# Transformer block: two gated attention branches between two half-weight feed-forwards

A Trainium2 kernel in Tile, and a series of changes to it. Each change is traced through the code, then its result is given.

The kernel holds activations transposed, eight `h` tiles of 128 features by 512 tokens, and multiplies in split form: `wunit` and `split` make a rounded high part and a remainder, and `mm3` adds three products in PSUM. Two `ffn` calls enclose two attention branches of eight heads each, one of them restricted to 128 keys per query by `score` and `topk`. `weave` alternates an attention generator with a filler generator of projection units; each `proj` unit is eight steps, its `post` runs as the next unit begins, and `later` delays the head normalisation by `LAG` ticks. TensorE follows code order under `manual_schedule`, while work on other engines may be reordered once its data and slots are ready. Tiles share slots by tag (`tmp`, `raw`, `mm`, `s` and others), and tracked dependencies supply the semaphores.

## The inputs

The reference program's inputs, by name, type and shape:

~~~text
x: float32 [1, 512, 1024]
ffn1_norm: float32 [1, 1024]
ffn1_w_gu: float32 [1, 1024, 5632]
ffn1_w_down: float32 [1, 2816, 1024]
mix_norm: float32 [1, 1024]
w_in: float32 [1, 1024, 5444]
b_gate: float32 [1, 2048]
q_norm_dsa: float32 [1, 64]
k_norm_dsa: float32 [1, 64]
q_norm_moba: float32 [1, 64]
k_norm_moba: float32 [1, 64]
w_branch_dsa: float32 [1, 512, 1024]
w_branch_moba: float32 [1, 512, 1024]
w_out: float32 [1, 1024, 1024]
ffn2_norm: float32 [1, 1024]
ffn2_w_gu: float32 [1, 1024, 5632]
ffn2_w_down: float32 [1, 2816, 1024]
rel_bias: float32 [32, 16]
~~~

## The kernel

This version passes the check below.

~~~python
import math
from contextlib import ExitStack
import numpy as np
import concourse.bass as bass
import concourse.tile as tile
from concourse import mybir
from concourse._compat import with_exitstack
from concourse.masks import make_identity
F32 = mybir.dt.float32
F32R = mybir.dt.float32r
AF = mybir.ActivationFunctionType
ALU = mybir.AluOpType
P = 128
S = 512
D = 1024
F = 2816
DH = 64
NB = 32
TOPK = 128
EPS = 1e-6
BIG = 1e30
NQ = S // P
KD = D // P
NF = F // P
TMPS, RAWS = 9, 2
AHEAD_A, AHEAD_B, GATES, GATES_B = 14, 14, 7, 3
PIN = (0, 20, 28, 31)
LAG = 11
SPIN = 10
HURRY = 200
EVERY = 2
C_QA, C_KA, C_VA, C_QB, C_KB, C_VB, C_QI, C_KI, C_G = 0, 512, 1024, 1536, 2048, 2560, 3072, 3328, 3396
U_QA, U_KA, U_QB, U_KB, U_QI, U_KI, U_G = 0, 4, 8, 12, 16, 18, 19
NOSYNC = mybir.DependencyInfo(mybir.DependencyClass.NoSync, mybir.DependencyReason.DATA)
def f32(ap):
    return ap.bitcast(F32)
@with_exitstack
def block_kernel(ctx, tc, x, gains, wgu1, wd1, w_in, w_v, wb_a, wb_b, w_out, wgu2, wd2, rel_bias, onehot, out):
    nc = tc.nc
    def pool(name, bufs=1, **kw):
        return ctx.enter_context(tc.tile_pool(name=name, bufs=bufs, **kw))
    cp = pool("const")
    sb = pool("sb")
    ps = pool("ps", space=bass.MemoryType.PSUM)
    dr = pool("dr", space=bass.MemoryType.DRAM)
    uid = [0]
    group = {"kind": None, "ops": [], "load": None}
    def table_op(kind, *a, **k):
        def after(prior, make):
            op = make()
            for x in prior:
                tc.add_manual_dep(op.ins, x.ins.name, NOSYNC, reason="table set")
            return op
        if group["kind"] != kind:
            prior, group["kind"], group["ops"], group["load"] = group["ops"][-16:], kind, [], None
            group["load"] = after(prior, lambda: nc.scalar.preload_act_table_set(kind))
        op = after([group["load"]], lambda: nc.scalar.activation(*a, **k))
        group["ops"].append(op)
        return op
    def sigmoid(*a, **k):
        table_op("sigmoid_and_others", *a, AF.Sigmoid, **k)
    def log_exp(out, src, fn, **k):
        table_op("natural_log_exp_and_others", out, src, fn, **k)
    ctx.enter_context(tc.manual_schedule(engines={mybir.EngineType.PE}))
    def T(tag, bufs, shape=(P, S), dt=F32, p=sb):
        uid[0] += 1
        return p.tile(list(shape), dt, tag=tag, name=f"{tag}{uid[0]}", bufs=bufs)
    def tmp(dt=F32):
        return T("tmp", TMPS, (P, S), dt)
    def mmps():
        return T("mm", 3, p=ps)
    def sps():
        return T("s", 2, p=ps)
    def tps():
        return T("pt", 2, p=ps)
    def wtiles(n):
        return (T(t, b, (P, 1024), dt)[:, 0:n] for t, b, dt in (("raw", RAWS, F32), ("whi", 3, F32R), ("wlo", 3, F32R)))
    def wsplit(raw, hi, lo, eng=nc.gpsimd):
        nc.scalar.activation(hi, raw, AF.Copy)
        eng.tensor_sub(lo, raw, f32(hi))
    def wunit(src):
        raw, hi, lo = wtiles(src.shape[1])
        nc.sync.dma_start(raw, src)
        wsplit(raw, hi, lo)
        return tuple(a.rearrange("p (k c) -> p k c", c=P) for a in (hi, lo))
    def mm3(pt, wh, wl, xh, xl, start, stop):
        nc.tensor.matmul(pt, wh, xh, start=start, stop=False)
        nc.tensor.matmul(pt, wh, xl, start=False, stop=False)
        nc.tensor.matmul(pt, wl, xh, start=False, stop=stop)
    def run(gen):
        for _ in gen:
            pass
    def together(gens):
        for _ in zip(*gens):
            pass
        for g in gens:
            run(g)
    def mmk(pt, w, xs):
        wh, wl = w
        n = wh.shape[1]
        for k in range(n):
            mm3(pt, wh[:, k, :], wl[:, k, :], xs[k][0], xs[k][1], k == 0, k == n - 1)
            yield
    def pair_a():
        return T("a", 16, (P, S), F32R), T("a", 16, (P, S), F32R)
    def split(dst, src):
        hi, lo = dst
        nc.scalar.activation(hi, src, AF.Copy)
        nc.vector.tensor_sub(lo, src, f32(hi))
        return dst
    HALF = (slice(0, DH), slice(DH, P))
    ident = cp.tile([P, P], F32, name="ident")
    make_identity(nc, ident)
    onesd = cp.tile([P, P], F32, name="onesd")
    nc.gpsimd.memset(onesd, 1.0 / D)
    bd = cp.tile([P, P], F32R, name="bd")
    nc.gpsimd.memset(f32(bd), 0.0)
    nc.gpsimd.memset(f32(bd)[0:DH, 0:DH], 1.0 / DH)
    nc.gpsimd.memset(f32(bd)[DH:P, DH:P], 1.0 / DH)
    idle = tmp()[:, 0:P]
    nc.vector.memset(idle, 0.0)
    warm = T("o", 1, p=ps)
    for _ in range(SPIN):
        nc.tensor.matmul(warm[:, 0:P], idle, idle, start=True, stop=True)
    G_N1, G_MIX, G_N2, G_BG, G_QA, G_KA, G_QB, G_KB = 0, 8, 16, 24, 40, 41, 42, 43
    gT = cp.tile([P, 44], F32, name="gT")
    nc.scalar.dma_start(gT, gains)
    epst = cp.tile([P, 1], F32, name="epst")
    nc.gpsimd.memset(epst, EPS)
    gqk = cp.tile([P, 4], F32, name="gqk")
    for i, f in enumerate((0.0625, -0.5, 0.0625, -0.5)):
        nc.gpsimd.tensor_scalar(gqk[:, i:i + 1], gT[:, G_QA + i:G_QA + i + 1], f, None, op0=ALU.mult)
    def blocks(a):
        return a.rearrange("p (t c) -> p t c", c=P)
    def rev(a):
        o = a[:, P - 1:P]
        return bass.AP(o.tensor, o.offset, [list(o.ap[0]), [P, NQ], [-1, P]])
    def gcol(i):
        return gT[:, i:i + 1]
    h = [cp.tile([P, S], F32, name=f"h{c}") for c in range(KD)]
    def scaled(c, g0, src):
        xh = T("x", 16, (P, S), F32R)
        xl = T("x", 16, (P, S), F32R)
        g = gcol(g0 + c)
        nc.scalar.activation(xh, src, AF.Copy, scale=g)
        nc.vector.scalar_tensor_tensor(xl, src, g, f32(xh), op0=ALU.mult, op1=ALU.subtract)
        return xh, xl
    def squares(c, ssum):
        if c == 0:
            nc.scalar.activation(ssum, h[c], AF.Square)
        else:
            sq = tmp()
            nc.scalar.activation(sq, h[c], AF.Square)
            nc.vector.tensor_add(ssum, ssum, sq)
    def norm_tile(c, g0, ssum):
        x2 = scaled(c, g0, h[c])
        squares(c, ssum)
        return x2
    def rsqrt_parts(v):
        y, b = tmp(), tmp()
        log_exp(y, v, AF.Ln, bias=epst)
        log_exp(y, y, AF.Exp, scale=-0.5)
        nc.scalar.activation(b, y, AF.Square)
        nc.vector.scalar_tensor_tensor(b, v, EPS, b, op0=ALU.add, op1=ALU.mult)
        return y, b
    def norm_r(ssum):
        p = tps()
        nc.tensor.matmul(p, onesd, ssum, start=True, stop=True)
        y, b = rsqrt_parts(p)
        r = T("R", 1)
        nc.vector.tensor_scalar(y, y, -0.5, None, op0=ALU.mult)
        nc.vector.scalar_tensor_tensor(r, b, -3.0, y, op0=ALU.add, op1=ALU.mult)
        return r
    PARTS = ((0, 8), (8, 8), (16, 6))
    whole, halves = (slice(0, S),), (slice(0, S // 2), slice(S // 2, S))
    def ffn(xs, wgu, wd, after, lead, halves=whole):
        tiles = []
        begun = [0]
        def start():
            f = begun[0]
            if f < NF:
                begun[0] += 1
                for pt, u in ((mmps(), f), (sps(), NF + f)):
                    tiles.append((pt, mmk(pt, wunit(wgu[u]), xs)))
        r = lead(tiles, start, begun)
        for f0, nf in PARTS:
            acts = []
            for f in range(f0, f0 + nf):
                if begun[0] <= f:
                    start()
                if f in hooks:
                    hooks.pop(f)()
                (pg, gg), (pu, gu) = tiles.pop(0), tiles.pop(0)
                run(gg)
                run(gu)
                g1, s, u1 = tmp(), tmp(), tmp()
                nc.vector.tensor_mul(g1, pg, r)
                sigmoid(s, g1)
                nc.vector.tensor_mul(u1, pu, r)
                nc.vector.tensor_mul(g1, g1, s)
                nc.vector.tensor_mul(u1, g1, u1)
                acts.append(split(pair_a(), u1))
            last = f0 + nf == NF
            for c in range(KD):
                w = wunit(wd[c][:, f0 * P:(f0 + nf) * P])
                for b in halves if last and c == KD - 1 else whole:
                    pd = mmps()[:, b]
                    run(mmk(pd, w, [[a[:, b] for a in x] for x in acts]))
                    nc.vector.scalar_tensor_tensor(h[c][:, b], pd, 0.5, h[c][:, b], op0=ALU.mult, op1=ALU.add)
                    if last:
                        after(c, b)
    xs1 = []
    ss1 = T("os", 1)
    def lead1(tiles, start, begun):
        ws = []
        for k in range(KD):
            nc.sync.dma_start(h[k], x[k * P:(k + 1) * P, :])
            if k % 2 == 0:
                pieces = [a.rearrange("p (k u c) -> p k u c", k=2, c=P) for a in wtiles(1024)]
            raw, hi, lo = (a[:, k % 2] for a in pieces)
            for i in range(2):
                nc.sync.dma_start(raw[:, 2 * i:2 * i + 2],
                                  wgu1[i * NF:i * NF + 2, :, k * P:(k + 1) * P].rearrange("u p c -> p u c"))
            ws.append((raw, hi, lo))
        pts = [f() for f in (mmps, mmps, sps, sps)]
        for k, (raw, hi, lo) in enumerate(ws):
            wsplit(raw, hi, lo, nc.vector)
            xs1.append(scaled(k, G_N1, h[k]))
            squares(k, ss1)
            if k == KD - 1:
                r = norm_r(ss1)
            for u, pt in enumerate(pts):
                mm3(pt, hi[:, u], lo[:, u], *xs1[k], k == 0, k == KD - 1)
        for u in (0, 2, 1, 3):
            tiles.append((pts[u], ()))
        begun[0] = 2
        start()
        return r
    tab = cp.tile([NB + 1, 16], F32, name="tab")
    nc.gpsimd.memset(tab, BIG)
    fd = dr.tile([16, 640], F32, name="fd")
    ohs = []
    def load_tables():
        nc.sync.dma_start(tab[0:NB, :], rel_bias)
        for i in range(2):
            ohs.append(tmp()[0:NB + 1, 0:320])
            nc.sync.dma_start(ohs[i], onehot[:, i * 320:(i + 1) * 320])
        nc.scalar.activation(tab[0:NB, :], tab[0:NB, :], AF.Copy, scale=-1.0)
    def make_tables():
        for i in range(2):
            p = tps()
            nc.tensor.matmul(p[0:16, 0:320], tab, ohs[i], start=True, stop=True)
            frev = tmp()[0:16, 0:320]
            nc.vector.tensor_copy(frev, p[0:16, 0:320])
            nc.sync.dma_start(fd[:, i * 320:(i + 1) * 320], frev)
    hooks = {4: load_tables, 6: make_tables}
    def bias_tile(hd):
        t = T("bias", 2)
        f0 = fd[hd:hd + 1, 0:S]
        nc.sync.dma_start(t, bass.AP(f0.tensor, f0.offset, [[1, P], [1, S]]))
        return t
    us = []
    ss2 = T("os", 1)
    ffn(xs1, wgu1, wd1, lambda c, b: us.append(norm_tile(c, G_MIX, ss2)), lead1)
    steps = [0]
    late = []
    def later(n, fn):
        late.append((steps[0] + n, fn))
    def tick():
        steps[0] += 1
        for x in [x for x in late if x[0] <= steps[0]]:
            late.remove(x)
            x[1]()
    def flush():
        while late:
            late.pop(0)[1]()
    def unit(src, xs, post):
        p = mmps()
        for _ in mmk(p, wunit(src), xs):
            tick()
            yield
        post(p)
    def proj(u, post):
        return unit(w_in[u], us, post)
    def ki_post(p):
        kx = tmp()
        nc.vector.tensor_mul(kx, p, r2)
        for b in HALF:
            nc.scalar.activation(ki[0][b, :], kx[0:DH, :], AF.Copy)
        for b in HALF:
            nc.vector.tensor_sub(ki[1][b, :], kx[0:DH, :], f32(ki[0])[0:DH, :])
        wx = tmp()
        nc.scalar.activation(blocks(wx)[DH:DH + 4], rev(kx)[DH:DH + 4], AF.Copy, scale=0.5)
        def tok():
            p = tps()
            for t in range(NQ):
                nc.tensor.transpose(p[:, t * 4:(t + 1) * 4], wx[DH:DH + 4, t * P:(t + 1) * P],
                                    ident[DH:DH + 4, DH:DH + 4])
            nc.vector.tensor_copy(wtok.rearrange("p t c -> p (t c)"), p[:, 0:16])
        later(9, tok)
    def qi_post(p):
        qx = tmp()
        nc.vector.tensor_mul(blocks(qx), rev(p), rev(r2))
        for e, b in enumerate(HALF):
            q = T("a", 16, (P, S), F32R)
            nc.scalar.activation(q[b, :], qx[b, :], AF.Copy)
            nc.vector.tensor_sub(q[HALF[1 - e], :], qx[b, :], f32(q)[b, :])
            qi.append(q)
    def qk_post(p, gain, isq, dst):
        q1 = tmp()
        nc.vector.tensor_mul(q1, p, r2)
        sq = tmp()
        sh, sl = tmp(F32R), tmp(F32R)
        nc.scalar.activation(sh, q1, AF.Square)
        nc.gpsimd.tensor_mul(sq, q1, q1)
        nc.gpsimd.tensor_sub(sl, sq, f32(sh))
        def norm():
            p2 = mmps()
            nc.tensor.matmul(p2, bd, sh, start=True, stop=False)
            nc.tensor.matmul(p2, bd, sl, start=False, stop=True)
            y, b = rsqrt_parts(p2)
            nc.vector.scalar_tensor_tensor(b, b, -3.0, y, op0=ALU.add, op1=ALU.mult)
            t = T("q" if isq else "k", 2, (P, 2, S), F32R)
            if isq:
                nc.vector.tensor_mul(blocks(y), rev(q1), rev(b))
                low = t
            else:
                nc.vector.tensor_mul(y, q1, b)
                low = T("kl", 2, (P, S), F32R)
            for e, h1 in enumerate(HALF):
                h2 = HALF[1 - e]
                g = gain[h1]
                nc.scalar.activation(t[h1, e, :], y[h1, :], AF.Copy, scale=g)
                if not isq:
                    nc.scalar.activation(t[h2, e, :], y[h1, :], AF.Copy, scale=g)
                nc.vector.scalar_tensor_tensor(t[h2, e, :] if isq else low[h1, :], y[h1, :], g, f32(t)[h1, e, :],
                                               op0=ALU.mult, op1=ALU.subtract)
            dst.extend([t] if isq else [t, low])
        later(LAG, norm)
    def v_units(br, j, dsts, bank=mmps):
        vs = []
        def post(t, p):
            for e, v in enumerate(vs):
                src = p[:, e * P:(e + 1) * P].rearrange("p (e d) -> p e d", e=2)
                nc.scalar.activation(v[:, t, :, 0, :], src, AF.Copy, scale=r2T[:, t:t + 1])
                nc.vector.scalar_tensor_tensor(v[:, t, :, 1, :], src, r2T[:, t:t + 1], f32(v)[:, t, :, 0, :],
                                               op0=ALU.mult, op1=ALU.subtract)
        ws = [wunit(w_v[4 * br + 2 * j + i]) for i in range(2)]
        wh, wl = ([a.rearrange("p k c -> p (k c)").rearrange("p (k c) -> p k c", k=4)[:, k] for a in w for k in range(4)]
                  for w in zip(*ws))
        for t in range(NQ):
            if t % 2 == 0:
                p = bank()
            o = p[:, (t % 2) * 256:(t % 2 + 1) * 256]
            b = slice(t * P, (t + 1) * P)
            for k in range(KD):
                mm3(o, us[k][0][:, b], us[k][1][:, b], wh[k], wl[k], k == 0, k == KD - 1)
                if k % 2:
                    tick()
                    yield
            if t == 1:
                vs.extend(T("v", 3, (P, NQ, 2, 2, DH), F32R) for _ in dsts)
                for v, dst in zip(vs, dsts):
                    dst.append(v.rearrange("p t e s d -> p t e (s d)"))
            if t % 2:
                post(t - 1, p[:, 0:256])
                post(t, o)
    def qk_units(br, pr, q, k):
        u = (U_QA, U_QB)[br] + pr
        g = 2 * br
        return [proj(u, lambda p: qk_post(p, gqk[:, g:g + 1], True, q)),
                proj(u + 4, lambda p: qk_post(p, gqk[:, g + 1:g + 2], False, k))]
    ki = [T("a", 16, (P, S), F32R) for _ in range(2)]
    qi = []
    wtok = cp.tile([P, NQ, 4], F32, name="wtok")
    WOFF = (0, 0, 256, 640)
    work = cp.tile([P, 1152], F32, name="work")
    def score(qt, hd):
        W = P * (qt + 1)
        acc = work[:, WOFF[qt]:WOFF[qt] + W]
        b = HALF[hd % 2]
        q = qi[hd][:, qt * P:(qt + 1) * P]
        p = sps()
        nc.tensor.matmul(p[:, 0:W], q, ki[0][:, 0:W], start=True, stop=False)
        nc.tensor.matmul(p[:, 0:W], q[b], ki[1][b, 0:W], start=False, stop=True)
        rl = tmp()
        with tc.high_priority(HURRY):
            nc.scalar.activation(rl[:, 0:W], p[:, 0:W], AF.Relu, scale=0.125)
        wc = wtok[:, qt, hd:hd + 1]
        if hd == 0:
            nc.vector.tensor_scalar(acc, rl[:, 0:W], wc, None, op0=ALU.mult)
        else:
            nc.vector.scalar_tensor_tensor(acc, rl[:, 0:W], wc, acc, op0=ALU.mult, op1=ALU.add)
        if hd == 3:
            dg = acc[:, qt * P:W]
            nc.gpsimd.affine_select(out=dg, in_=dg, pattern=[[-1, P]], compare_op=ALU.is_ge, fill=-3e38,
                                    base=P - 1, channel_multiplier=-1)
    def topk(qt):
        W = P * (qt + 1)
        acc = work[:, WOFF[qt]:WOFF[qt] + W]
        for i in range(TOPK // 8):
            m8 = T("m8", 4, (P, 8))
            op = nc.vector.max(out=m8, in_=acc)
            if i == 0:
                tc.add_manual_dep(op.ins, sums[PIN[qt]].ins.name, NOSYNC, reason="after the attention's own steps")
            nc.vector.match_replace(out=acc, in_to_replace=m8, in_values=acc, imm_value=-2e38)
        nc.vector.tensor_scalar(acc, acc, -2e38, BIG, op0=ALU.not_equal, op1=ALU.mult)
    PTW = 1664
    pts = [[cp.tile([P, PTW], F32R, name=f"pt{i}{j}") for j in range(2)] for i in range(2)]
    for i in range(2):
        for j in range(2):
            nc.gpsimd.memset(f32(pts[i][j])[:, 1408:1536], 0.0)
    sums = {}
    def attention(br, pairs, outs, extra):
        sel = br == 0
        bias, prob, tms, osum = {}, {}, {}, {}
        def table(hd):
            if hd < 8:
                bias[hd] = bias_tile(br * 8 + hd)
        def rows(qt):
            return T(f"l{qt}", 1, (P, P * (qt + 1)))
        def masks(i):
            if sel and i < 32 and i % 4:
                hd, qt = divmod(i, 4)
                W = P * (qt + 1)
                tms[i] = rows(qt)
                nc.gpsimd.tensor_add(tms[i], bias[hd][:, S - W:S], work[:, WOFF[qt]:WOFF[qt] + W])
        def logits(i):
            if i >= 32:
                return
            hd, qt = divmod(i, 4)
            if qt == 0:
                table(hd + 1)
            e = hd % 2
            b = HALF[e]
            (q,), (k, kl), _ = pairs[hd // 2]
            W = P * (qt + 1)
            N = max(W, 256)
            p = sps()
            qb = q[:, e, qt * P:(qt + 1) * P]
            nc.tensor.matmul(p[:, 0:N], qb, k[:, e, 0:N], start=True, stop=False)
            nc.tensor.matmul(p[:, 0:N], qb[b], kl[b, 0:N], start=False, stop=True)
            masks(i + 1)
            pe = tms.pop(i) if i in tms else rows(qt)
            st = T("st", 8, (P, 4))
            with tc.high_priority(HURRY):
                sums[i] = nc.vector.tensor_tensor_reduce(
                    out=pe, in0=p[:, 0:W], in1=pe if sel and qt else bias[hd][:, S - W:S],
                    scale=1.0, scalar=3e38, op0=ALU.add, op1=ALU.min, accum_out=st[:, 0:1])
                log_exp(pe, pe, AF.Exp, bias=st[:, 0:1], scale=-1.0, accum_out=st[:, 1:2])
                nc.vector.reciprocal(st[:, 2:3], st[:, 1:2])
                nc.vector.tensor_scalar(pe, pe, st[:, 2:3], None, op0=ALU.mult)
            prob[i] = pe
        def turn(i):
            hd, qt = divmod(i, 4)
            pe = prob.pop(i)
            pp = tps()
            for kt in range(qt + 1):
                nc.tensor.transpose(pp[:, kt * P:(kt + 1) * P], pe[:, kt * P:(kt + 1) * P], ident)
            def dst(a):
                o = a[:, qt * P + P - 1:qt * P + P]
                return bass.AP(o.tensor, o.offset, [list(o.ap[0]), [384, qt + 1], [-1, P]])
            src = pp[:, 0:(qt + 1) * P].rearrange("p (k c) -> p k c", c=P)
            pth, ptl = pts[hd % 2]
            nc.scalar.activation(dst(pth), src, AF.Copy)
            nc.vector.tensor_sub(dst(ptl), src, dst(f32(pth)))
        def values(hd):
            e = hd % 2
            v = pairs[hd // 2][2][0]
            pth, ptl = pts[hd % 2]
            po = T("o", 1, p=ps)
            for kt in range(NQ):
                q0 = min(kt, 2) * P
                c = 384 * kt + q0
                nc.tensor.matmul(po[:, q0:S], v[:, kt, e, :], pth[:, c:c + S - q0], start=kt == 0, stop=False)
                nc.tensor.matmul(po[:, q0:S], v[:, kt, e, :], ptl[:, c:c + S - q0], start=False, stop=kt == NQ - 1)
            if e == 0:
                osum[0] = T("os", 1)
            ot = tmp()
            with tc.high_priority(HURRY):
                nc.scalar.activation(ot[0:DH, :], po[DH:P, :], AF.Copy)
                nc.vector.tensor_add(osum[0][e * DH:(e + 1) * DH, :], po[0:DH, :], ot[0:DH, :])
            if e == 1:
                outs.append(split(pair_a(), osum[0]))
        table(0)
        logits(0)
        yield 2
        logits(1)
        yield 1
        for i in range(32):
            logits(i + 2)
            yield 1
            turn(i)
            yield 1
            if i % 4 == 1 and i > 4:
                values(i // 4 - 1)
            if extra and i % EVERY == 0:
                extra.pop(0)()
            yield 1
        yield 3
        values(7)
    def weave(att, filler, ahead):
        for _ in range(ahead):
            next(filler, None)
        for n in att:
            for _ in range(n):
                next(filler, None)
    def chain(units):
        for u in units:
            yield from u
    open_q = {}
    def gate(gi, keep):
        def post(p):
            if gi in (3, 4):
                g1 = T("kl", 2)
            elif gi in (5, 6) and gi < GATES:
                g1 = open_q.setdefault(0, T("q", 2, (P, 2, S)) if gi == 5 else None)[:, gi - 5, :]
            else:
                g1 = tmp()
            nc.vector.tensor_mul(g1, p, r2)
            keep[gi] = g1
        return proj(U_G + gi, post)
    def branch(wb, c, o, post):
        return unit(wb[c], o, post)
    def opened(gi):
        g1 = gates.pop(gi)
        sigmoid(g1, g1, bias=gcol(G_BG + gi))
        return g1
    moba, dsa = ([([], [], []) for _ in range(4)] for _ in range(2))
    def qk(br, pr):
        return qk_units(br, pr, *(dsa, moba)[br][pr][0:2])
    def vv(br, j, **kw):
        return v_units(br, j, [a[2] for a in (dsa, moba)[br][2 * j:2 * j + 2]], **kw)
    ps3 = [mmps() for _ in range(2)]
    together([mmk(p, wunit(w_in[U_QB + 4 * i]), us) for i, p in enumerate(ps3)])
    v0 = vv(1, 0, bank=sps)
    next(v0)
    r2 = norm_r(ss2)
    for _ in range(6):
        next(v0)
    p = tps()
    for t in range(NQ):
        nc.tensor.transpose(p[:, t:t + 1], r2[0:1, t * P:(t + 1) * P], ident[0:1, 0:1])
    r2T = cp.tile([P, NQ], F32, name="r2T")
    nc.vector.tensor_copy(r2T, p[:, 0:NQ])
    qk_post(ps3[0], gqk[:, 2:3], True, moba[0][0])
    qk_post(ps3[1], gqk[:, 3:4], False, moba[0][1])
    run(v0)
    for u, post in ((U_KI, ki_post), (U_QI, qi_post), (U_QI + 1, qi_post)):
        run(proj(u, post))
    ob, oa = [], []
    extra = [lambda qt=qt, hd=hd: score(qt, hd) for qt in range(1, NQ) for hd in range(4)]
    gates = {}
    fill = chain(qk(1, 1) + qk(1, 2) + [vv(1, 1)] + qk(1, 3) + [gate(KD + c, gates) for c in range(GATES_B)]
                 + qk(0, 0) + [vv(0, 0)])
    weave(attention(1, moba, ob, extra), fill, AHEAD_B)
    run(fill)
    for qt in range(1, NQ):
        topk(qt)
    mixb = [T("a", 16) for _ in range(KD)]
    for c in range(KD):
        if c + GATES_B < KD:
            run(gate(KD + c + GATES_B, gates))
        g1 = opened(KD + c)
        run(branch(wb_b, c, ob, lambda p: nc.vector.tensor_mul(mixb[c], p, g1)))
    fill = chain(qk(0, 1) + qk(0, 2) + [vv(0, 1)] + qk(0, 3) + [gate(c, gates) for c in range(GATES)])
    weave(attention(0, dsa, oa, []), fill, AHEAD_A)
    run(fill)
    flush()
    mixed = []
    for c in range(KD):
        if c + GATES < KD:
            run(gate(c + GATES, gates))
        g1 = opened(c)
        ma = tmp()
        run(branch(wb_a, c, oa, lambda p: nc.vector.tensor_mul(ma, p, g1)))
        nc.vector.tensor_add(ma, ma, mixb[c])
        if c < 3:
            m = T("kqk"[c], 2, (P, 2, S), F32R)
            dst = m[:, 0, :], m[:, 1, :]
        else:
            dst = pair_a()
        mixed.append(split(dst, ma))
    ss3 = T("os", 1)
    xs2 = []
    def wout_post(c, p):
        nc.vector.tensor_add(h[c], p, h[c])
        xs2.append(norm_tile(c, G_N2, ss3))
    ps2 = [mmps() for _ in range(2)]
    together([mmk(p, wunit(w_out[c]), mixed) for c, p in enumerate(ps2)])
    for c, p in enumerate(ps2):
        wout_post(c, p)
    for c in range(2, KD):
        run(unit(w_out[c], mixed, lambda p: wout_post(c, p)))
    def lead2(tiles, start, begun):
        start()
        together([t[1] for t in tiles])
        start()
        next(tiles[2][1])
        return norm_r(ss3)
    def emit(c, b):
        nc.sync.dma_start(out[c * P:(c + 1) * P, b], h[c][:, b])
    ffn(xs2, wgu2, wd2, emit, lead2, halves)
def _onehot():
    i = np.arange(640)
    d = 511 - i
    df = np.maximum(d, 1).astype(np.float32)
    large = 16 + (np.log(df / np.float32(16)) / np.float32(math.log(8)) * np.float32(16)).astype(np.int32)
    b = np.where(d < 16, d, np.minimum(large, NB - 1))
    b = np.where(d < 0, NB, b)
    return (np.arange(NB + 1)[:, None] == b[None, :]).astype(np.float32)
def _units(w, cols=None, n=P):
    cols = range(0, w.shape[1], n) if cols is None else cols
    return np.stack([w[:, c:c + n].reshape(-1, P, n).transpose(1, 0, 2).reshape(P, -1) for c in cols])
def kernel(**inputs):
    import concourse.bacc as bacc
    from concourse.bass_utils import run_bass_kernel_spmd
    nc = bacc.Bacc("TRN2", target_bir_lowering=False, num_devices=1)
    arrays, args = {}, []
    def add(name, a):
        a = np.ascontiguousarray(a)
        arrays[f"in_{name}_dram"] = a
        args.append(nc.dram_tensor(f"in_{name}_dram", a.shape, mybir.dt.from_np(a.dtype), kind="ExternalInput").ap())
    w = {n: np.asarray(a)[0] for n, a in inputs.items() if n != "rel_bias"}
    gains = [w[n].reshape(-1, P) for n in ("ffn1_norm", "mix_norm", "ffn2_norm", "b_gate")]
    gains += [np.tile(w[n], 2)[None] for n in ("q_norm_dsa", "k_norm_dsa", "q_norm_moba", "k_norm_moba")]
    add("x", w["x"].T)
    add("gains", np.concatenate(gains).T)
    add("ffn1_w_gu", _units(w["ffn1_w_gu"]))
    add("ffn1_w_down", _units(w["ffn1_w_down"]))
    add("w_in", _units(w["w_in"], [c + P * i for c, n in ((C_QA, 4), (C_KA, 4), (C_QB, 4), (C_KB, 4), (C_QI, 2),
                                                          (C_KI, 1), (C_G, 16)) for i in range(n)]))
    add("w_v", np.concatenate([_units(w["w_in"][r:r + S], [c], 256) for c0 in (C_VA, C_VB) for c in (c0, c0 + 256)
                               for r in (0, S)]))
    for name in ("w_branch_dsa", "w_branch_moba", "w_out", "ffn2_w_gu", "ffn2_w_down"):
        add(name, _units(w[name]))
    add("rel_bias", inputs["rel_bias"])
    add("onehot", _onehot())
    o = nc.dram_tensor("out_0_dram", (D, S), F32, kind="ExternalOutput").ap()
    with tile.TileContext(nc) as tc:
        block_kernel(tc, *args, o)
    r = run_bass_kernel_spmd(nc, [arrays], core_ids=[0])
    return np.ascontiguousarray(r.results[0]["out_0_dram"].T)[None]
~~~

## The check

Each version is built for the chip and then run in the instruction-level simulator with its race detector on. The run must end, and the outputs must be finite and agree with the reference within bounds. A version can fail by a data race (a PSUM bank conflict among them), a semaphore race, a deadlock, NaN or inf, wrong values, a read of memory that it has not written, or a refusal by the build. The simulator fills memory that was never written with NaN and refuses most reads of bytes that still belong to an earlier tile. Tile gives a tile its slot at its first write; tiles of one tag take their slots in the order in which the code first writes them, while other ready work may be reordered; a deadlock over slots is found when the kernel is built.

## Change 1, to the kernel above

~~~diff
--- before.py
+++ after.py
@@ -111,8 +111,6 @@
     HALF = (slice(0, DH), slice(DH, P))
     ident = cp.tile([P, P], F32, name="ident")
     make_identity(nc, ident)
-    onesd = cp.tile([P, P], F32, name="onesd")
-    nc.gpsimd.memset(onesd, 1.0 / D)
     bd = cp.tile([P, P], F32R, name="bd")
     nc.gpsimd.memset(f32(bd), 0.0)
     nc.gpsimd.memset(f32(bd)[0:DH, 0:DH], 1.0 / DH)
@@ -164,8 +162,9 @@
         nc.vector.scalar_tensor_tensor(b, v, EPS, b, op0=ALU.add, op1=ALU.mult)
         return y, b
     def norm_r(ssum):
-        p = tps()
-        nc.tensor.matmul(p, onesd, ssum, start=True, stop=True)
+        p, ones = tps(), tmp()[:, 0:P]
+        nc.gpsimd.memset(ones, 1.0 / D)
+        nc.tensor.matmul(p, ones, ssum, start=True, stop=True)
         y, b = rsqrt_parts(p)
         r = T("R", 1)
         nc.vector.tensor_scalar(y, y, -0.5, None, op0=ALU.mult)
~~~

The change removes the constant tile `onesd` and has `norm_r` fill a 128-column slice of a `tmp` tile with `1.0 / D` on each call. Two things are to be checked: whether every element of `ones` that the matmul reads is written before it in each call of `norm_r`, and whether the added `tmp` tile always gets one of the nine slots without waiting on a later-written tile.

`nc.gpsimd.memset(ones, 1.0 / D)` fills the slice `tmp()[:, 0:P]`: 128 partitions by 128 columns, each 1/1024, the value `onesd` held. `nc.tensor.matmul(p, ones, ssum, start=True, stop=True)` reads those 128 columns and none of the other 384. The tile is new in each of `norm_r(ss1)`, `norm_r(ss2)` and `norm_r(ss3)`, and each call fills its own tile before the matmul, so the tracked dependency gives every matmul written data.

In `lead1` the `tmp` tiles ahead of `ones` are `idle`, read last by the warm-up matmuls, and the `sq` tiles, read last by adds into `ssum`. `norm_r(ss2)` follows the first `ffn` and precedes every `qk_post` and `gate`. `norm_r(ss3)` follows the loop that consumes the last gate. No tile ahead of `ones` needs a later `tmp` write for its release. `ones` ends with one matmul that needs `ssum` and a `pt` bank, so `ones`, `y` and `b` take three of nine slots and no circle forms.

Verdict: it passes the check.

Result: the version passed the check.

## Change 2, to the kernel above

~~~diff
--- before.py
+++ after.py
@@ -22,7 +22,7 @@
 NQ = S // P
 KD = D // P
 NF = F // P
-TMPS, RAWS = 9, 2
+TMPS, RAWS = 7, 3
 AHEAD_A, AHEAD_B, GATES, GATES_B = 14, 14, 7, 3
 PIN = (0, 20, 28, 31)
 LAG = 11
~~~

The change lowers the slots of tag `tmp` from nine to seven and raises those of tag `raw` from two to three. Two things are to be checked: whether the `raw` and `tmp` slots together still fit the SBUF budget, and whether the `tmp` tiles held by `gate`, `qk_post` and its delayed `norm` can take seven slots in code order without one waiting on a later-written tile.

A `tmp` slot is 512 fp32 values, 2,048 bytes per partition; a `raw` slot is 1,024, or 4,096 bytes. Nine and two make 26,624 bytes, and seven and three make 26,624 as well. The pool keeps its size and fits.

With `GATES_B` at 3, gates 8, 9 and 10 each hold a `tmp` tile until `nc.vector.tensor_mul(mixb[c], p, g1)` after the weave. `qk(0, 0)` follows. Its two posts are eight ticks apart and `LAG` is 11, so the query's `norm` is coded after the key's `qk_post`. The query's `sh` and `sl` go free through its `norm` matmuls, but its `q1` stays. Three gates, that `q1`, and the key's `q1`, `sq` and `sh` fill seven slots; the key's `sl` needs an eighth.

The query's `q1` waits for `y` and `b`, first written after `sl`. The key's `sq` and `sh` wait for the subtraction into `sl`, and its `q1` for the `norm` that reads `sl`. The gates wait for branch matmuls, which TensorE runs after that `norm`. No slot returns: deadlock.

Verdict: it deadlocks.

Result: the version deadlocked.

~~~text
DeadlockException: Deadlock detected!
Tile whi892_4698 (needed by I-4701, InstActivation from kernel.py::79) is waiting for a slot of tag 'whi' of pool 'sb' (bufs=3); all of that tag's slots are held by whi801_4297, whi804_4303, whi887_4663.
Tile raw904_4771 (needed by I-4774, InstDMACopy from kernel.py::83) is waiting for a slot of tag 'raw' of pool 'sb' (bufs=3); all of that tag's slots are held by raw891_4697, raw895_4717, raw900_4751.
Tile bias982_5170 (needed by I-5171, InstDMACopy from kernel.py::260) is waiting for a slot of tag 'bias' of pool 'sb' (bufs=2); all of that tag's slots are held by bias954_5059, bias955_5061.
[cut]
~~~

## Change 3, to the kernel above

~~~diff
--- before.py
+++ after.py
@@ -23,12 +23,9 @@
 KD = D // P
 NF = F // P
 TMPS, RAWS = 9, 2
-AHEAD_A, AHEAD_B, GATES, GATES_B = 14, 14, 7, 3
+AHEAD_A, AHEAD_B, GATES, GATES_B = 12, 12, 6, 2
 PIN = (0, 20, 28, 31)
-LAG = 11
-SPIN = 10
-HURRY = 200
-EVERY = 2
+LAG = 9
 C_QA, C_KA, C_VA, C_QB, C_KB, C_VB, C_QI, C_KI, C_G = 0, 512, 1024, 1536, 2048, 2560, 3072, 3328, 3396
 U_QA, U_KA, U_QB, U_KB, U_QI, U_KI, U_G = 0, 4, 8, 12, 16, 18, 19
 NOSYNC = mybir.DependencyInfo(mybir.DependencyClass.NoSync, mybir.DependencyReason.DATA)
@@ -117,11 +114,11 @@
     nc.gpsimd.memset(f32(bd), 0.0)
     nc.gpsimd.memset(f32(bd)[0:DH, 0:DH], 1.0 / DH)
     nc.gpsimd.memset(f32(bd)[DH:P, DH:P], 1.0 / DH)
-    idle = tmp()[:, 0:P]
+    idle = tmp()
     nc.vector.memset(idle, 0.0)
     warm = T("o", 1, p=ps)
-    for _ in range(SPIN):
-        nc.tensor.matmul(warm[:, 0:P], idle, idle, start=True, stop=True)
+    for _ in range(10):
+        nc.tensor.matmul(warm[:, 0:S // 4], idle[:, 0:P], idle[:, 0:S // 4], start=True, stop=True)
     G_N1, G_MIX, G_N2, G_BG, G_QA, G_KA, G_QB, G_KB = 0, 8, 16, 24, 40, 41, 42, 43
     gT = cp.tile([P, 44], F32, name="gT")
     nc.scalar.dma_start(gT, gains)
@@ -160,8 +157,8 @@
         y, b = tmp(), tmp()
         log_exp(y, v, AF.Ln, bias=epst)
         log_exp(y, y, AF.Exp, scale=-0.5)
-        nc.scalar.activation(b, y, AF.Square)
-        nc.vector.scalar_tensor_tensor(b, v, EPS, b, op0=ALU.add, op1=ALU.mult)
+        nc.vector.scalar_tensor_tensor(b, v, EPS, y, op0=ALU.add, op1=ALU.mult)
+        nc.vector.tensor_mul(b, b, y)
         return y, b
     def norm_r(ssum):
         p = tps()
@@ -172,8 +169,7 @@
         nc.vector.scalar_tensor_tensor(r, b, -3.0, y, op0=ALU.add, op1=ALU.mult)
         return r
     PARTS = ((0, 8), (8, 8), (16, 6))
-    whole, halves = (slice(0, S),), (slice(0, S // 2), slice(S // 2, S))
-    def ffn(xs, wgu, wd, after, lead, halves=whole):
+    def ffn(xs, wgu, wd, after, lead):
         tiles = []
         begun = [0]
         def start():
@@ -202,13 +198,11 @@
                 acts.append(split(pair_a(), u1))
             last = f0 + nf == NF
             for c in range(KD):
-                w = wunit(wd[c][:, f0 * P:(f0 + nf) * P])
-                for b in halves if last and c == KD - 1 else whole:
-                    pd = mmps()[:, b]
-                    run(mmk(pd, w, [[a[:, b] for a in x] for x in acts]))
-                    nc.vector.scalar_tensor_tensor(h[c][:, b], pd, 0.5, h[c][:, b], op0=ALU.mult, op1=ALU.add)
-                    if last:
-                        after(c, b)
+                pd = mmps()
+                run(mmk(pd, wunit(wd[c][:, f0 * P:(f0 + nf) * P]), acts))
+                nc.vector.scalar_tensor_tensor(h[c], pd, 0.5, h[c], op0=ALU.mult, op1=ALU.add)
+                if last:
+                    after(c)
     xs1 = []
     ss1 = T("os", 1)
     def lead1(tiles, start, begun):
@@ -224,8 +218,8 @@
             ws.append((raw, hi, lo))
         pts = [f() for f in (mmps, mmps, sps, sps)]
         for k, (raw, hi, lo) in enumerate(ws):
+            xs1.append(scaled(k, G_N1, h[k]))
             wsplit(raw, hi, lo, nc.vector)
-            xs1.append(scaled(k, G_N1, h[k]))
             squares(k, ss1)
             if k == KD - 1:
                 r = norm_r(ss1)
@@ -261,7 +255,7 @@
         return t
     us = []
     ss2 = T("os", 1)
-    ffn(xs1, wgu1, wd1, lambda c, b: us.append(norm_tile(c, G_MIX, ss2)), lead1)
+    ffn(xs1, wgu1, wd1, lambda c: us.append(norm_tile(c, G_MIX, ss2)), lead1)
     steps = [0]
     late = []
     def later(n, fn):
@@ -384,8 +378,7 @@
         nc.tensor.matmul(p[:, 0:W], q, ki[0][:, 0:W], start=True, stop=False)
         nc.tensor.matmul(p[:, 0:W], q[b], ki[1][b, 0:W], start=False, stop=True)
         rl = tmp()
-        with tc.high_priority(HURRY):
-            nc.scalar.activation(rl[:, 0:W], p[:, 0:W], AF.Relu, scale=0.125)
+        nc.scalar.activation(rl[:, 0:W], p[:, 0:W], AF.Relu, scale=0.125)
         wc = wtok[:, qt, hd:hd + 1]
         if hd == 0:
             nc.vector.tensor_scalar(acc, rl[:, 0:W], wc, None, op0=ALU.mult)
@@ -443,13 +436,11 @@
             masks(i + 1)
             pe = tms.pop(i) if i in tms else rows(qt)
             st = T("st", 8, (P, 4))
-            with tc.high_priority(HURRY):
-                sums[i] = nc.vector.tensor_tensor_reduce(
-                    out=pe, in0=p[:, 0:W], in1=pe if sel and qt else bias[hd][:, S - W:S],
-                    scale=1.0, scalar=3e38, op0=ALU.add, op1=ALU.min, accum_out=st[:, 0:1])
-                log_exp(pe, pe, AF.Exp, bias=st[:, 0:1], scale=-1.0, accum_out=st[:, 1:2])
-                nc.vector.reciprocal(st[:, 2:3], st[:, 1:2])
-                nc.vector.tensor_scalar(pe, pe, st[:, 2:3], None, op0=ALU.mult)
+            sums[i] = nc.vector.tensor_tensor_reduce(out=pe, in0=p[:, 0:W], in1=pe if sel and qt else bias[hd][:, S - W:S],
+                                           scale=1.0, scalar=3e38, op0=ALU.add, op1=ALU.min, accum_out=st[:, 0:1])
+            log_exp(pe, pe, AF.Exp, bias=st[:, 0:1], scale=-1.0, accum_out=st[:, 1:2])
+            nc.vector.reciprocal(st[:, 2:3], st[:, 1:2])
+            nc.vector.tensor_scalar(pe, pe, st[:, 2:3], None, op0=ALU.mult)
             prob[i] = pe
         def turn(i):
             hd, qt = divmod(i, 4)
@@ -477,9 +468,8 @@
             if e == 0:
                 osum[0] = T("os", 1)
             ot = tmp()
-            with tc.high_priority(HURRY):
-                nc.scalar.activation(ot[0:DH, :], po[DH:P, :], AF.Copy)
-                nc.vector.tensor_add(osum[0][e * DH:(e + 1) * DH, :], po[0:DH, :], ot[0:DH, :])
+            nc.scalar.activation(ot[0:DH, :], po[DH:P, :], AF.Copy)
+            nc.vector.tensor_add(osum[0][e * DH:(e + 1) * DH, :], po[0:DH, :], ot[0:DH, :])
             if e == 1:
                 outs.append(split(pair_a(), osum[0]))
         table(0)
@@ -494,7 +484,7 @@
             yield 1
             if i % 4 == 1 and i > 4:
                 values(i // 4 - 1)
-            if extra and i % EVERY == 0:
+            if extra:
                 extra.pop(0)()
             yield 1
         yield 3
@@ -598,9 +588,9 @@
         start()
         next(tiles[2][1])
         return norm_r(ss3)
-    def emit(c, b):
-        nc.sync.dma_start(out[c * P:(c + 1) * P, b], h[c][:, b])
-    ffn(xs2, wgu2, wd2, emit, lead2, halves)
+    def emit(c):
+        nc.sync.dma_start(out[c * P:(c + 1) * P, :], h[c])
+    ffn(xs2, wgu2, wd2, emit, lead2)
 def _onehot():
     i = np.arange(640)
     d = 511 - i
~~~

The change shortens the lookahead, gate and lag counts, drops the priority hints and the split last tile, runs `score` every step, and reorders arithmetic in `rsqrt_parts`. Two things are to be checked: whether each pair's `q`, `k` and `v` are appended before `logits` and `values` unpack them under the new counts, and whether `b` in `rsqrt_parts` still equals `(v + EPS)` times `y` squared.

A `proj` unit takes eight filler steps, its `post` opens the next unit, and `norm` follows nine ticks later. In either weave the `q` and `k` of pairs 1, 2 and 3 are therefore appended at ticks 17 and 25, 33 and 41, 65 and 73. `logits(8 * p)` is traced after 12 + 3 + 3(8p − 2) steps: 33, 57 and 81. The second `vv` appends its two `v` tiles at step 41, and `values(4)` comes at step 80. Pair 0 of the first weave has both `norm` calls on the sixteenth tick of `v0`; `qk(0, 0)` has its own at ticks 97 and 105, inside the filler's 112. Each unpack finds its tiles.

`y` is complete after the `AF.Exp` pass. The next line sets `b` to `(v + EPS) * y`, and `nc.vector.tensor_mul(b, b, y)` multiplies by the unchanged `y` again, giving `(v + EPS)` times `y` squared. Only `v` lies in PSUM, within the one PSUM tensor input that the Trainium skill's PSUM page allows a VectorE instruction.

Verdict: it passes the check.

Result: the version passed the check.

## Change 4, on top of change 3

~~~diff
--- before.py
+++ after.py
@@ -78,7 +78,8 @@
     def wunit(src):
         raw, hi, lo = wtiles(src.shape[1])
         nc.sync.dma_start(raw, src)
-        wsplit(raw, hi, lo)
+        nc.scalar.activation(hi, raw, AF.Copy)
+        nc.gpsimd.tensor_sub(lo, raw, f32(hi))
         return tuple(a.rearrange("p (k c) -> p k c", c=P) for a in (hi, lo))
     def mm3(pt, wh, wl, xh, xl, start, stop):
         nc.tensor.matmul(pt, wh, xh, start=start, stop=False)
@@ -219,7 +220,8 @@
         pts = [f() for f in (mmps, mmps, sps, sps)]
         for k, (raw, hi, lo) in enumerate(ws):
             xs1.append(scaled(k, G_N1, h[k]))
-            wsplit(raw, hi, lo, nc.vector)
+            nc.scalar.activation(hi, raw, AF.Copy)
+            nc.vector.tensor_sub(lo, raw, f32(hi))
             squares(k, ss1)
             if k == KD - 1:
                 r = norm_r(ss1)
@@ -249,7 +251,7 @@
             nc.sync.dma_start(fd[:, i * 320:(i + 1) * 320], frev)
     hooks = {4: load_tables, 6: make_tables}
     def bias_tile(hd):
-        t = T("bias", 2)
+        t = T("bias", 1)
         f0 = fd[hd:hd + 1, 0:S]
         nc.sync.dma_start(t, bass.AP(f0.tensor, f0.offset, [[1, P], [1, S]]))
         return t
~~~

The change writes the body of `wsplit` out at its two call sites and lowers the slots of tag `bias` from two to one. Two things are to be checked: whether the `bias` tile requested by `table(hd + 1)` can wait for every remaining reader of `bias[hd]` without any of them depending on it, and whether the inlined operations keep each site's engines and operands.

`logits(4 * hd)` calls `table(hd + 1)`, whose DMA is the first write of the next `bias` tile and with one slot waits for all readers of `bias[hd]`. In branch 1 those are four `tensor_tensor_reduce` calls, for `i` from 4·hd to 4·hd + 3. In branch 0 they are the reduce at `qt` 0 and the three adds in `masks` for `qt` 1 to 3. They need `s` banks, row tiles, `st` and `work`. None reads `bias[hd + 1]`, whose first reader is in `logits(4 * hd + 4)`. The matmuls of `logits` never touch `bias`, and the `turn` calls coded between them use results of `bias[hd]` or of an earlier head, so TensorE can run what all four readers wait for, and ready weight loads may pass the waiting DMA. The wait ends, one head at a time.

In `wunit` the old call used the default `eng=nc.gpsimd`; the written-out lines are `nc.scalar.activation(hi, raw, AF.Copy)` and `nc.gpsimd.tensor_sub(lo, raw, f32(hi))`. In `lead1` the call passed `nc.vector`, and the subtraction there is `nc.vector.tensor_sub(lo, raw, f32(hi))`. Engines, operands and order at both sites are those of `wsplit`.

Verdict: it passes the check.

Result: the version passed the check.

## Change 5, on top of change 1

~~~diff
--- before.py
+++ after.py
@@ -22,8 +22,8 @@
 NQ = S // P
 KD = D // P
 NF = F // P
-TMPS, RAWS = 9, 2
-AHEAD_A, AHEAD_B, GATES, GATES_B = 14, 14, 7, 3
+TMPS, RAWS = 7, 3
+AHEAD_A, AHEAD_B, GATES, GATES_B = 14, 14, 6, 2
 PIN = (0, 20, 28, 31)
 LAG = 11
 SPIN = 10
@@ -284,12 +284,12 @@
     def ki_post(p):
         kx = tmp()
         nc.vector.tensor_mul(kx, p, r2)
+        wx = tmp()
+        nc.scalar.activation(blocks(wx)[DH:DH + 4], rev(kx)[DH:DH + 4], AF.Copy, scale=0.5)
         for b in HALF:
             nc.scalar.activation(ki[0][b, :], kx[0:DH, :], AF.Copy)
         for b in HALF:
             nc.vector.tensor_sub(ki[1][b, :], kx[0:DH, :], f32(ki[0])[0:DH, :])
-        wx = tmp()
-        nc.scalar.activation(blocks(wx)[DH:DH + 4], rev(kx)[DH:DH + 4], AF.Copy, scale=0.5)
         def tok():
             p = tps()
             for t in range(NQ):
~~~

The change sets `TMPS` to seven, `RAWS` to three, `GATES` to six and `GATES_B` to two, and writes `wx` before `ki` in `ki_post`. Two things are to be checked: whether every gate from `GATES` and `GATES_B` gets storage that lasts until `opened` uses it, and whether two held gates and overlapping `qk_post` and `norm` tiles can progress within seven `tmp` slots.

Gates 0 to 2 take `tmp` tiles, 3 and 4 take `kl`, and 5 takes half of a `q` tile. `gi < GATES` sends gate 6 to `tmp`, and gates 6 and 7 are made in the `mixed` loop. The `kl` slots lose their last key readers at `logits(23)` and `logits(31)`; `mixed` at `c` 1 uses the other `q` slot. Gates 8 and 9 take `tmp`, and 10 to 15 are made in the `mixb` loop. Each tile lasts until its product reads it.

In `qk(0, 0)` the query's `norm` matmuls release its `sh` and `sl` without a new `tmp` tile. Two gates, the query's `q1` and the key's `q1`, `sq`, `sh` and `sl` make seven. `sq` ends once `sl` is written, and `y` takes its slot. `b` waits for the key's `norm` matmuls, which release `sh` and `sl`. TensorE reaches them: the `values(5)` copy and add that free `po` precede the key's tiles, and the `v` post frees the third `mm` bank without `tmp`. `b` is then written, the query's `q1` ends, and the rest follow.

Verdict: it passes the check.

Result: the version passed the check.
